# A change to a kernel

A Trainium2 kernel in raw Bass for eight cores. Each change is traced through the code before it is run; then its result is given, and at the end why.

## The inputs

From the reference program:

~~~python
D_MODEL = 1024
BATCH = 8
SEQ = 4096
DEPTH = 1
DEC_BATCH = 32
DEC_SEQ = 32
PAST_LEN = 2048
CHUNK = 64
N_PAST_CHUNKS = 8
N_BAND = N_PAST_CHUNKS + 1
D_CONV = D_MODEL // 2
D_ATT = D_MODEL - D_CONV
HEAD_DIM = 64
N_HEADS = D_ATT // HEAD_DIM
CONV_W = 3
REL_CLIP = 128
N_REL = 2 * REL_CLIP + 1
D_PLE = 256
EPS = 1e-6
SPLITS = (D_CONV, D_CONV, D_CONV, D_CONV, D_ATT, D_ATT, D_ATT, D_ATT)
D_IN = sum(SPLITS)
def setup_inputs(seed: int = 0) -> dict:
    key = jax.random.key(seed)
    ks = jax.random.split(key, 20)
    kv_win = min(N_PAST_CHUNKS * CHUNK, PAST_LEN)
    f32 = jnp.float32
    nrm = lambda k, shape, s: jax.random.normal(k, shape, f32) * s
    return {
        "x_prompt": nrm(ks[0], (BATCH, SEQ, D_MODEL), 1.0),
        "x_sample": nrm(ks[1], (DEC_BATCH, DEC_SEQ, D_MODEL), 1.0),
        "cache_k": nrm(ks[2], (DEPTH, DEC_BATCH, kv_win, N_HEADS, HEAD_DIM), 1.0),
        "cache_v": nrm(ks[3], (DEPTH, DEC_BATCH, kv_win, N_HEADS, HEAD_DIM), 1.0),
        "state_conv": nrm(ks[4], (DEPTH, DEC_BATCH, CONV_W - 1, D_CONV), 1.0),
        "p_prompt": nrm(ks[5], (DEPTH, BATCH, SEQ, D_PLE), 1.0),
        "p_sample": nrm(ks[6], (DEPTH, DEC_BATCH, DEC_SEQ, D_PLE), 1.0),
        "norm_in": 1.0 + nrm(ks[7], (DEPTH, D_MODEL), 0.02),
        "w_in": nrm(ks[8], (DEPTH, D_MODEL, D_IN), D_MODEL ** -0.5),
        "conv_w": nrm(ks[9], (DEPTH, CONV_W, D_CONV), CONV_W ** -0.5),
        "rel_bias": nrm(ks[10], (DEPTH, N_HEADS, N_REL), 0.5),
        "norm_conv": 1.0 + nrm(ks[11], (DEPTH, D_CONV), 0.02),
        "norm_att": 1.0 + nrm(ks[12], (DEPTH, D_ATT), 0.02),
        "w_out": nrm(ks[13], (DEPTH, D_CONV + D_ATT, D_MODEL), (D_CONV + D_ATT) ** -0.5),
        "ple_norm": 1.0 + nrm(ks[14], (DEPTH, D_MODEL), 0.02),
        "w_ple_gate": nrm(ks[15], (DEPTH, D_MODEL, D_MODEL), D_MODEL ** -0.5),
        "w_ple_proj": nrm(ks[16], (DEPTH, D_PLE, D_MODEL), D_PLE ** -0.5),
        "final_norm": 1.0 + nrm(ks[17], (D_MODEL,), 0.02),
    }
~~~

## The kernel

This version passes the check below. Parts that the changes do not touch are left out, as marked.

~~~python
import numpy as np
from contextlib import ExitStack
import concourse.bass as bass
import concourse.mybir as mybir
from concourse.bass_utils import run_bass_kernel_spmd
F32 = mybir.dt.float32
BF16 = mybir.dt.bfloat16
AF = mybir.ActivationFunctionType
ALU = mybir.AluOpType
D = 1024
NT = 33
SAMPLE = 32
EPS = 1e-6
N_CORES = 8
MASK = -1.0e30
RING = 6
XS = 6
XT = 4
GROUP = 4
NW = 82
CHUNK_OF = [i // 4 if i < 64 else 16 + (i - 64) // 2 for i in range(NW)]
NCHUNK = 25
CAST_BY = [("DVE", "ACT", "DVE", "POOL")[i % 4] if i < 64 else ("ACT", "DVE", "POOL", "DVE")[i % 4] for i in range(NW)]
PLACE = [0, 1, 2, 3, 4, 5] * 2 + [0, 1, 2, 3, 4, 5, 2, 3, 4, 5, 4, 5, 4]
KINDS = ("q", "k", "v", "h", "c", "a", "b", "z")
COL = {"h": 0, "b": 512, "c": 1024, "z": 1536, "q": 2048, "k": 2560, "v": 3072, "a": 3584}
W_IN = {k: 8 * i + 8 for i, k in enumerate(KINDS)}
W_OUT, W_P, W_G = 72, 74, 82
class Engine:
    def __init__(self, e):
        self.e, self.passed = e, {}
    def wait_ge(self, sem, n):
        if n > 0 and self.passed.get(sem.name, 0) < n:
            self.passed[sem.name] = n
            self.e.wait_ge(sem, n)
PERIOD = 26.0
FIRST = {"q": (13.0, 2.6), "k": (21.5, 1.8), "v": (31.0, 1.8), "a": (36.5, 12.0), "h": (46.0, 10.5), "c": (50.0, 10.5), "b": (54.0, 10.5), "z": (58.0, 10.5), "S": (28.5, 14.4), "st": (64.5, 10.5), "wo": (78.0, 10.0), "g": (95.0, 14.0)}
THEN = {"q": 0.0, "k": 3.25, "h": 6.5, "c": 9.75, "v": 13.0, "a": 16.25, "b": 19.5, "z": 22.75, "S": 11.3, "st": 32.0, "wo": 53.5, "g": 70.0}
APART = 3.6, 6.5
AFTER_S = 8.7
SECOND, RAMP = 94.0, 30.0
CAST_DUE = 10.0, 3.2
LOADER = "SP"
LAST = {n: {k: 0.0 for k in ("q", "k", "v", "h", "c", "a", "b", "z", "S", "st", "wo", "g")} for n in (29, 30, 31, 32)}
SLACK = {"x": 2.0, "ystore": 2.0, "Tx": 0.5, "fin": 0.5, "sqx": 0.0, "scx": 0.0, "TP": 0.1, "Tm": 0.0}
LATE = {'x': -26, 'sqx': -17, 'rx': -15, 'scx': -12, 'Tx': -9, 'q': 4.0, 'k': 4.0, 'v': 4.0, 'a': 3.0, 'sa': 4.5, 'h': 4.0, 'u': 4.0, 'b': 5.0, 'z': 3.0, 'sz': 4.5, 'sqc': 9.0, 'y': 2.0, 'sqa': 5.0, 'rd': 3.0, 'rr': 6.0, 'ys': 8.0, 'Ty': 9.0, 'sqm': 7.0, 'rm': 9.0, 'scm': 11.0, 'Tm': 13.0, 'sqf': 12.0, 'rf': 14.0, 'fin': 17.0, 'ystore': 19.0, 'm1': 4.0, 't': 3.0, 'gm': 5.0, 'gx': 7.0, 'm': 1.5, 'e': 3.0, 'TP': 4.0, 'hist': 8.0, 'taps': 8.0, 'pT': -12.0}
AHEAD, LAG, EARLY = 6.0, 0.14, 12.0
LENGTH = {"X": 0.7, "P": 1.79, "S": 0.58, "V": 0.31, "st": 0.12, "wo": 1.75, "g": 1.75, "p": 0.45,
          "sqx": 1.26, "scx": 1.16, "q": 0.6, "k": 0.6, "a": 0.61, "h": 0.6, "z": 0.61, "vf": 0.6, "sqc": 0.66, "sqa": 0.83, "e": 1.0, "sqm": 1.26, "scm": 1.16, "t": 0.6, "sqf": 1.26,
          "xT": 1.25, "mask": 0.4, "sm": 0.35, "tab": 3.0, "v": 0.7, "sa": 0.69, "u": 0.7, "taps": 4.0, "b": 0.7, "sz": 1.42, "m": 0.83, "y": 1.62, "rd": 0.16, "ys": 0.66, "m1": 0.76, "gm": 0.69, "fin": 1.3,
          "rx": 0.95, "hist": 0.2, "rr": 1.2, "rm": 0.95, "gx": 1.29, "rf": 0.95, "pT": 0.63, "gf": 2.9, "ck": 0.6, "cv": 0.6,
          "x": 0.46, "Tx": 1.32, "TP": 1.32, "Ty": 1.32, "Tm": 1.32, "ystore": 0.46, "ko": 0.46, "vo": 0.46, "co": 0.46, "rel": 0.46, "gain": 0.46}
FIXED = {"S": 0.4, "V": 0.1, "e": 0.35, "m": 0.15}
SLOW = (50.0, 1.35), (140.0, 1.12)
TRANSFER = {"L": 3.2, "gain": 1.6, "rel": 1.2, "x": 1.6, "Tx": 2.0, "TP": 1.27, "Ty": 1.0, "Tm": 2.0, "ystore": 1.6, "ko": 0.8, "vo": 0.8, "co": 0.3, "pT": 0.3, "ck": 0.9, "cv": 0.9}
BEFORE, AFTER = 0.6, 1.15
ENGINE = {}
for _e, _names in (("PE", "X P S V st wo g p"), ("ACT", "sqx scx q k a h z vf sqc sqa e sqm scm t sqf"), ("DVE", "xT mask sm tab v sa u taps b sz m y rd ys m1 gm fin"),
                   ("POOL", "rx hist rr rm gx rf pT gf ck cv"), ("SP", "x Tx TP Ty Tm ystore ko vo co")):
    for _n in _names.split():
        ENGINE[_n] = _e
READ_BY = {"q": "q", "k": "k", "v": "v", "a": "sa", "h": "h", "c": "u", "b": "b", "z": "sz", "st": "rd", "wo": "m1", "g": "t", "p": "gm"}
def keeps(n):
    return n >= NT - 5
def kv_index(n):
    return n - (NT - 5)
def tenant(c):
    return max((b for b in range(c) if PLACE[b] == PLACE[c]), default=None)
def due_times(n):
    if n < GROUP:
        t = {k: first + more * n for k, (first, more) in FIRST.items()}
        score, apart, stat, wo, g = t["S"], APART[0], t["st"], t["wo"], t["g"]
    else:
        b = SECOND + RAMP * min(n - GROUP, 2) + PERIOD * max(n - GROUP - 2, 0)
        early = LAST.get(n, {})
# ... lines 76 to 85 left out
def tile_work(n):
    d = due_times(n)
    P = {k: d["P", n, k] for k in KINDS}
    S, V3, st, wo, g = [d["S", n, j] for j in range(4)], d["V", n, 3], d["st", n, 0], d["wo", n, 0], d["g", n, 0]
    Tx = ("X", n - 2, 0) if n < GROUP else ("X", n - 2, 0) if n == GROUP else ("Tx", n - 1, 0)
    work = {
        ("x", n, 0): ([("ystore", n - XS, 0)], P["q"] + LATE["x"]), ("sqx", n, 0): ([("x", n, 0), Tx, ("rx", n - 2, 0)], P["q"] + LATE["sqx"]), ("rx", n, 0): ([("sqx", n, 0)], P["q"] + LATE["rx"]),
        ("scx", n, 0): ([("rx", n, 0)], P["q"] + LATE["scx"]),
        ("q", n, 0): ([("P", n, "q"), ("S", n - XT, 3)], P["q"] + LATE["q"]), ("k", n, 0): ([("P", n, "k"), ("S", n - 2, 3) if n >= RING else None, ("vo", n - 1, 0)], P["k"] + LATE["k"]),
        ("v", n, 0): ([("P", n, "v"), ("V", n - 2, 3) if n >= RING else None], P["v"] + LATE["v"]),
        ("a", n, 0): ([("P", n, "a"), EV], P["a"] + LATE["a"]), ("sa", n, 0): ([("a", n, 0), ("y", n - 2, 0)], P["a"] + LATE["sa"]),
# ... lines 97 to 109 left out
    else:
        work["Tx", n, 0] = ([("scx", n, 0), ("P", n - XT, "z")], P["q"] + LATE["Tx"])
    for h in range(2):
        w, e = d["wo", n, h], d["g", n, h]
        work["m1", n, h] = ([("wo", n, h), ("rr", n, 0)], w + LATE["m1"])
        work["t", n, h] = ([("g", n, h), ("gx", n - 1, h), ("sqf", n - 1, 0)], e + LATE["t"])
        work["gm", n, h] = ([("p", n, h), ("t", n, h)], e + LATE["gm"])
        work["gx", n, h] = ([("gm", n, h), ("scm", n, 0)], e + LATE["gx"])
    for h in range(8):
        j, s = h // 2, S[h // 2] + 0.8 * (h % 2)
        work["m", n, h] = ([("S", n, j)], s + LATE["m"])
        work["e", n, h] = ([("m", n, h)] + [("TP", n - (j < 2), (h - 4) % 8 // 2 * 2 + e) for e in range(2)], s + LATE["e"])
        work["TP", n, h] = ([("e", n, h), ("V", n, j - 2) if j > 1 else ("V", n - 1, j + 2)], s + LATE["TP"])
    if keeps(n):
        work["vf", n, 0] = ([("v", n, 0), ("ko", n, 0)], P["v"] + 6)
        work["ko", n, 0] = ([("k", n, 0)], P["k"] + 5)
        work["vo", n, 0] = ([("vf", n, 0)], P["v"] + 7)
    if n >= NT - 2:
        work["co", n, 0] = ([("hist", n, 0)], P["c"] + 12)
    if n == SAMPLE:
        work["sm", 0, 0] = ([("e", SAMPLE - 1, 7)], S[0])
    return work
EV = "ev"
def cast_before(n):
    return [("W", max(i for i in range(n) if CAST_BY[i] == e), 0) for e in ("DVE", "ACT", "POOL")]
def pe_needs(u):
    what, n, j = u
    if what == "X":
        return [("scx", n, 0), ("xT", n - 2, 0)]
    if what == "P":
        out = [("Tx", n, 0), ("xT", n, 0), ("P", n - 1, j), *cast_before(W_IN[j])]
        out += {"q": [("S", n - XT, 3)], "k": [("S", n - 2, 3)], "v": [("V", n - 2, 3)], "a": [("V", n - 2, 3), ("P", n, "c")], "h": [("P", n - 1, "c")], "c": [("P", n, "h"), ("P", n - 3, "z")], "b": [("P", n, "c"), ("P", n - 1, "z")], "z": [("wo", n - 2, 1)]}.get(j, [])
        if j == "z":
            out += [("P", n, k) for k in KINDS if k != "z"]
        return out
    if what == "S":
        return [("e", n, 2 * j - 1) if j else ("e", n - 1, 7), ("q", n, 0), ("k", n, 0), ("tab", 0, 0), ("mask", 0, 0)] + ([("ck", s, j) for s in range(4)] + [("sm", 0, 0)] if n == SAMPLE else [])
    if what == "V":
        return [("TP", n, 2 * j), ("TP", n, 2 * j + 1), ("v", n, 0), ("V", n, j - 1) if j else ("y", n - 1, 0)] + ([("cv", s, j) for s in range(4)] if n == SAMPLE else [])
    if what == "st":
        return [("sqc", n, 0), ("wo", n - 2, 1)]
    if what == "wo":
        return [("Ty", n, 0), ("sz", n, 0), ("wo", n, 0) if j else ("wo", n - 1, 1), *cast_before(W_OUT)]
    if what == "g":
        return [("Tm", n, 0), ("p", n, 0) if j else ("p", n - 1, 1), ("gx", n - 2, 1), *cast_before(W_G)]
    return [("g", n, j), ("pT", n, 0), *cast_before(W_P)]
def make_plan():
    work = {}
    for n in range(NT):
        for u, due in due_times(n).items():
            work[u] = ("PE", LENGTH[u[0]], pe_needs(u), due, due - AHEAD if n >= GROUP else 0.0)
        for u, (follows, due) in tile_work(n).items():
            work[u] = (ENGINE[u[0]], LENGTH[u[0]], follows, due, due - EARLY if u[0] in ("x", "sqx") and n >= GROUP else 0.0)
# ... lines 163 to 169 left out
        work[u] = ("SP", 0.45, [], i - 40.0, 0.0)
# ... lines 171 to 177 left out
        for what, unit in (("ck", "S"), ("cv", "V")):
# ... lines 179 to 184 left out
    free = {"PE": 2.0, "ACT": 2.5, "DVE": 6.6, "POOL": 5.8, "SP": 1.0}
    orders, end, start, turns, uses = {e: [] for e in free}, {}, {}, [], []
    count, followers, ready = {}, {}, {e: [] for e in free}
    for u, (engine, _, follows, *_) in work.items():
        names = {f for f in follows if f is not None and f != EV and f in work}
        count[u] = len(names)
        for f in names:
            followers.setdefault(f, []).append(u)
        if not names:
            ready[engine].append(u)
    rings, coming, left, clock = {"SP": [], "ACT": [], "POOL": []}, [], {}, 0.0
    def length(u):
        t, f = work[u][1], FIXED.get(u[0])
        if f is not None and u[1] < GROUP:
            t = f + (t - f) * (u[1] + 1) / 5
        if u[0] == "TP" or work[u][0] != "PE":
            return t
        return t * next((more for until, more in SLOW if free["PE"] < until), 1.0)
    def landed(u, t):
        end[u] = t
        for f in followers.get(u, ()):
            count[f] -= 1
            if not count[f]:
                ready[work[f][0]].append(f)
    def transfers(until):
# ... lines 210 to 212 left out
        if busy:
            t = min(t, clock + len(busy) * min(left[r[0]] for r in busy))
        if t > until or t == 1e9:
            return False
        for r in busy:
            left[r[0]] -= (t - clock) / len(busy)
        clock = max(clock, t)
        for r in busy:
            if left[r[0]] < 1e-6:
                u = r.pop(0)
                landed(u, t + AFTER + (1.4 if u[0] == "pT" else 0.0))
        while coming and coming[0][0] <= t:
            _, u = coming.pop(0)
            left[u] = TRANSFER[u[0]] * (min(u[1] + 1, 5) / 5 if u[0] == "TP" else 1.0)
            rings[work[u][0]].append(u)
        return True
    def at(u):
        engine, _, follows, _, early = work[u]
        t = max([free[engine], early] + [end[f] + (0.0 if work[f][0] == engine else LAG) + SLACK.get(u[0], 0.0) for f in follows if f in end])
        if u[0] in ("P", "st", "wo", "g", "p") and len(turns) >= 3:
            before = turns[-3]
            reads = [(READ_BY[before[2] if before[0] == "P" else before[0]], before[1], 0 if before[0] in ("P", "st") else before[2])]
            if before[0] == "P" and before[2] == "v" and keeps(before[1]):
                reads.append(("vf", before[1], 0))
            for r in reads:
                if r not in end:
                    return None
                t = max(t, end[r] + LAG)
        if EV in follows and len(uses) >= 2:
            n, k = uses[-2]
            r = ({"a": "sa", "h": "u", "z": "sz"}[k], n, 0)
            if r not in end:
                return None
            t = max(t, end[r] + LAG)
        return t
    while sum(map(len, orders.values())) < len(work):
        best = None
        for engine, units in ready.items():
# ... lines 251 to 258 left out
        t, engine, u = best
# ... lines 260 to 262 left out
        free[engine] = t + length(u)
# ... lines 264 to 275 left out
ORDERS, START, END, TURNS, EV_USES = make_plan()
PE_ORDER, ACT_ORDER, DVE_ORDER, POOL_ORDER, SP_ORDER = (ORDERS[e] for e in ("PE", "ACT", "DVE", "POOL", "SP"))
TURN_NO = {u: i for i, u in enumerate(TURNS)}
EV_NO = {u: i for i, u in enumerate(EV_USES)}
def keys_from(n):
    return 128 * max(0, 4 - n)
def key_pieces(n):
    out = []
    for b in range(keys_from(n) // 128, 5):
        r = ((n - 4 + b) % RING) * 128
        if out and out[-1][0] + out[-1][1] == 128 * b and out[-1][2] + out[-1][1] == r and 128 * b != 512:
            out[-1][1] += 128
        else:
            out.append([128 * b, 128, r])
    return out
CHUNKS = ((0, 0, 576), (64, 64, 640))
def half_of(n):
    return n % 2 if n < GROUP else 0
def build_program():
    nc = bass.Bass("TRN2", target_bir_lowering=False, dynamic_dma_scratch_size=4096)
    di = lambda n, s: nc.dram_tensor(n, s, F32, kind="ExternalInput").ap()
    do = lambda n, s: nc.dram_tensor(n, s, F32, kind="ExternalOutput").ap()
    xa = di("xa", [NT * 128, 1024]); pa = di("pa", [NT, 128, 256])
    ck = di("ck", [4, 128, 2048]); cv = di("cv", [4, 128, 2048])
# ... lines 300 to 304 left out
    with es:
        sbt = lambda n, s, d: es.enter_context(nc.sbuf_tensor(n, s, d))
# ... lines 307 to 310 left out
        T = sbt("T", [128, 4, 2, 192], BF16)
        KT = sbt("KT", [128, 4, RING * 128], BF16)
        V = sbt("V", [128, RING, 512], BF16)
        KC = sbt("KC", [128, 2, 2048], BF16)
        VC = sbt("VC", [128, 2, 2048], BF16)
        QT = sbt("QT", [128, XT, 4, 128], BF16)
# ... lines 317 to 325 left out
        Pe = sbt("Pe", [128, 2, 2, 640], BF16)
        PT = sbt("PT", [128, 2, 2, 5, 128], BF16)
# ... lines 328 to 331 left out
        pT = sbt("pT", [128, 2, 2, 128], BF16)
        gf = sbt("gf", [128, 1024], F32)
        sqc = sbt("sqc", [128, 512], BF16)
# ... lines 335 to 349 left out
        scores_ps = es.enter_context(nc.psum_tensor("scores", [128, 2, 1024], F32))
        pv_ps = es.enter_context(nc.psum_tensor("pv", [128, 512], F32))
        banks = [es.enter_context(nc.psum_tensor(f"bk{i}", [128, 512], F32)) for i in range(3)]
# ... lines 353 to 355 left out
        sem = lambda n: es.enter_context(nc.semaphore(n))
# ... lines 357 to 368 left out
        s_S, s_max, s_exp, s_rc, s_PV, s_pvd, s_y32, s_sqa, s_ys, s_yT = (sem("a_" + n) for n in ("S", "max", "exp", "rc", "PV", "pvd", "y32", "sqa", "ys", "yT"))
        s_PT = [sem(f"a_PT{i}") for i in range(2)]
# ... lines 371 to 378 left out
        PE, ACT, DVE, POOL, SP = (Engine(x) for x in (nc.tensor, nc.scalar, nc.vector, nc.gpsimd, nc.sync))
        T_, S_, V_, G_, Y_ = nc.tensor, nc.scalar, nc.vector, nc.gpsimd, nc.sync
# ... lines 381 to 386 left out
        def place_of(c):
            k = PLACE[c]
            if k < 4:
                return (Wout, Wg)[k // 2][:, 4 * (k % 2):4 * (k % 2) + 4, :].rearrange("p a b -> p (a b)").bitcast(F32)
            return (KC, VC)[k - 4][:].rearrange("p a b -> p (a b)").bitcast(F32)
        def stage(i):
            c = CHUNK_OF[i]
            k, width = i - CHUNK_OF.index(c), 512 if i < 64 else 1024
            return place_of(c)[:, width * k:width * k + width]
        def wait_weights(E, n):
            E.wait_ge(s_wact, CAST_BY[:n].count("ACT"))
            E.wait_ge(s_wdve, CAST_BY[:n].count("DVE"))
            E.wait_ge(s_wpool, CAST_BY[:n].count("POOL"))
        def load(E, c):
            if tenant(c) is not None:
                wait_weights(E, NW - CHUNK_OF[::-1].index(tenant(c)))
            E.e.dma_start(out=place_of(c), in_=wa[128 * c:128 * c + 128, :]).then_inc(s_wst[PLACE[c]], 16)
        def landing(i):
            c = CHUNK_OF[i]
            return s_wst[PLACE[c]], 16 * PLACE[:c + 1].count(PLACE[c])
        def ev_of(n, k):
            return ev[:, EV_NO[n, k] % 2, :]
        def wait_ev(E, n, k):
            i = EV_NO[n, k] - 2
            if i >= 0:
                b, kind = EV_USES[i]
                E.wait_ge({"a": s_a, "h": s_u, "z": s_yc}[kind], b + 1)
        def bank_of(unit):
            return banks[TURN_NO[unit] % 3]
# ... lines 416 to 430 left out
        def x_turn(n):
            return (n - GROUP) // 2 + 1
        def pe_program():
            def transpose_x(n):
                PE.wait_ge(s_scx, n + 1)
                PE.wait_ge(s_g32, 3)
                PE.wait_ge(s_xTd, n - 1)
                for d in range(8):
                    i = T_.matmul(scores_ps[:, n % 2, 128 * d:128 * d + 128], lhsT=xsb[:, n % 2, 128 * d:128 * d + 128], rhs=ident, start=True, stop=True, skip_group_check=True)
                i.then_inc(s_X, 1)
# ... lines 441 to 459 left out
            def scores(n, j):
                PE.wait_ge(s_q, n + 1)
                PE.wait_ge(s_k, n + 1)
                PE.wait_ge(s_exp, 2 * (4 * n + j))
                if n in (0, SAMPLE):
                    PE.wait_ge(s_mask, 2 if n else 1)
# ... lines 466 to 468 left out
                Q = QT[:, n % XT, j, :]
# ... lines 470 to 483 left out
                else:
# ... lines 485 to 492 left out
                    for w in range(2):
                        for p, a, b in ((0, 384, 512), (64, 512, 640), (0, 512, 576), (64, 448, 512)):
                            for e in range(2):
                                if a >= keys_from(n):
                                    t, r = a - 384 - p, slice(64 * e, 64 * e + 64)
                                    i = T_.matmul(scores_ps[p:p + 64, e, a:b], lhsT=both[r], rhs=T[r, j, w, t:t + b - a], start=False, stop=(w == 1), skip_group_check=True, tile_position=(64 * e, p))
                i.then_inc(s_S, 1)
            def products(n, j):
                PE.wait_ge(s_PT[j % 2], 32 * ((4 * n + j) // 2 + 1))
                PE.wait_ge(s_v, n + 1)
                PE.wait_ge(s_pvd, n)
                if n == SAMPLE:
                    PE.wait_ge(s_cv[j % 2], 64 * (j // 2 + 1))
                for e in range(2):
                    c = 128 * j + 64 * e
                    if n == SAMPLE:
                        for t in range(4):
                            for s in range(4):
                                T_.matmul(pv_ps[32 * s:32 * s + 32, c:c + 64], lhsT=PT[:, j % 2, e, t, 32 * s:32 * s + 32], rhs=VC[:, j % 2, 512 * s + 128 * t + 64 * e:512 * s + 128 * t + 64 * e + 64],
                                          start=(t == 0), stop=False, skip_group_check=True, tile_position=(0, 32 * s))
                        i = T_.matmul(pv_ps[:, c:c + 64], lhsT=PT[:, j % 2, e, 4, :], rhs=V[:, n % RING, c:c + 64], start=False, stop=True, skip_group_check=True)
                    else:
                        b0 = keys_from(n) // 128
                        for b in range(b0, 5):
                            i = T_.matmul(pv_ps[:, c:c + 64], lhsT=PT[:, j % 2, e, b, :], rhs=V[:, (n - 4 + b) % RING, c:c + 64],
                                          start=(b == b0), stop=(b == 4), skip_group_check=True)
                i.then_inc(s_PV, 1)
            def statistics(n):
                wait_turn(("st", n, 0))
                bank = bank_of(("st", n, 0))
                PE.wait_ge(s_sqc, n + 1)
                for j in range(4):
                    i = T_.matmul(bank[:, 0:1], lhsT=sqc[:, 128 * j:128 * j + 128], rhs=ones[:, 0:1], start=(j == 0), stop=(j == 3), skip_group_check=True)
                i.then_inc(s_st, 1)
            def out_project(n, h):
                wait_turn(("wo", n, h))
                bank = bank_of(("wo", n, h))
                if n == 0:
                    wait_weights(PE, W_OUT)
                PE.wait_ge(s_yc, n + 1)
                for j in range(4):
                    T_.matmul(bank[:], lhsT=yc[:, n % 2, 128 * j:128 * j + 128], rhs=Wout[:, j, 512 * h:512 * h + 512], start=(j == 0), stop=False)
                PE.wait_ge(s_yT, 16 * (n + 1))
                for j in range(4):
                    i = T_.matmul(bank[:], lhsT=yaT[:, n % 2, j, :], rhs=Wout[:, 4 + j, 512 * h:512 * h + 512], start=False, stop=(j == 3))
                i.then_inc(s_wo, 1)
            def gate(n, h):
                wait_turn(("g", n, h))
                bank = bank_of(("g", n, h))
                if n == 0:
                    wait_weights(PE, W_G)
                PE.wait_ge(s_mT, 16 * (n + 1))
                for d in range(8):
                    i = T_.matmul(bank[:], lhsT=xs1T[:, n % 2, d, :], rhs=Wg[:, d, 512 * h:512 * h + 512], start=(d == 0), stop=(d == 7))
                i.then_inc(s_g, 1)
            def embed(n, h):
                wait_turn(("p", n, h))
                bank = bank_of(("p", n, h))
                if n == 0:
                    wait_weights(PE, W_P)
                PE.wait_ge(s_pT[n % 2], 16 * (n // 2 + 1))
                for c in range(2):
                    i = T_.matmul(bank[:], lhsT=pT[:, n % 2, c, :], rhs=Wp[:, c, 512 * h:512 * h + 512], start=(c == 0), stop=(c == 1))
                i.then_inc(s_p, 1)
# ... lines 557 to 574 left out
        def act_program():
            def cast(i):
                dst, gain, d = weights[i]
                ACT.wait_ge(*landing(i))
                if gain == "p":
                    S_.mul(out=dst, in_=stage(i), mul=0.5).then_inc(s_wact, 1)
                else:
                    ACT.wait_ge(s_g32, 2)
                    if gain in "yg":
                        wait_weights(ACT, 64 if gain == "y" else W_OUT)
                    g = {"q": gq, "in": gin, "y": gy, "g": gple}[gain]
                    S_.activation(out=dst, in_=stage(i), func=AF.Copy, scale=g[:, d:d + 1]).then_inc(s_wact, 1)
            def square_x(n):
                ACT.wait_ge(s_x[n % XS], 16 * (n // XS + 1))
                if n <= GROUP:
                    ACT.wait_ge(s_X, n - 1)
                else:
                    ACT.wait_ge(s_xT[(n - 1) % 2], 16 * x_turn(n - 1))
                ACT.wait_ge(s_rx, n - 1)
                ACT.wait_ge(s_cst, 2)
                S_.activation(out=xsb[:, half_of(n)], in_=xr[:, n % XS, :], func=AF.Square, accum_out=st[:, n % 2, 0:1]).then_inc(s_sqx, 1)
            def scale_x(n):
                ACT.wait_ge(s_rx, n + 1)
                ACT.wait_ge(s_sqx, n + 1)
                S_.activation(out=xsb[:, half_of(n)], in_=xr[:, n % XS, :], func=AF.Copy, scale=st[:, n % 2, 1:2]).then_inc(s_scx, 1)
            def queries(n):
                ACT.wait_ge(s_P["q"], n + 1)
                ACT.wait_ge(s_S, 4 * (n - XT + 1))
                S_.copy(out=QT[:, n % XT], in_=bank_of(("P", n, "q"))[:].rearrange("p (j t) -> p j t", t=128)).then_inc(s_q, 1)
            def keys(n):
                ACT.wait_ge(s_P["k"], n + 1)
                if n >= RING:
                    ACT.wait_ge(s_S, 4 * (n - 1))
                bank = bank_of(("P", n, "k"))
                c = 128 * (n % RING)
                S_.copy(out=KT[:, :, c:c + 128], in_=bank[:].rearrange("p (j t) -> p j t", t=128)).then_inc(s_k, 1)
                if keeps(n):
                    ACT.wait_ge(s_vo, 16 * kv_index(n))
                    S_.copy(out=kvst, in_=bank[:]).then_inc(s_kf, 1)
            def values_full(n):
                if keeps(n):
                    ACT.wait_ge(s_v, n + 1)
                    ACT.wait_ge(s_ko, 16 * (kv_index(n) + 1))
                    S_.copy(out=kvst, in_=bank_of(("P", n, "v"))[:]).then_inc(s_vf, 1)
            def tanh_a(n):
                ACT.wait_ge(s_P["a"], n + 1)
                wait_ev(ACT, n, "a")
                S_.activation(out=ev_of(n, "a"), in_=bank_of(("P", n, "a"))[:], func=AF.Tanh, scale=0.5).then_inc(s_ta, 1)
            def copy_h(n):
                ACT.wait_ge(s_P["h"], n + 1)
                wait_ev(ACT, n, "h")
                S_.copy(out=ev_of(n, "h"), in_=bank_of(("P", n, "h"))[:]).then_inc(s_h, 1)
            def tanh_z(n):
                ACT.wait_ge(s_P["z"], n + 1)
                wait_ev(ACT, n, "z")
                S_.activation(out=ev_of(n, "z"), in_=bank_of(("P", n, "z"))[:], func=AF.Tanh, scale=0.5).then_inc(s_tz, 1)
            def square_conv(n):
                ACT.wait_ge(s_yc, n + 1)
                ACT.wait_ge(s_X, GROUP)
                ACT.wait_ge(s_st, n)
                S_.activation(out=sqc[:], in_=yc[:, n % 2, :], func=AF.Square).then_inc(s_sqc, 1)
            def square_att(n):
                ACT.wait_ge(s_y32, n + 1)
                if n < GROUP:
                    ACT.wait_ge(s_X, GROUP)
                else:
                    ACT.wait_ge(s_ys, n)
                junk = xsb[:, 1, 0:512] if n < GROUP else y32[:, (n + 1) % 2].bitcast(BF16)[:, 0:512]
                S_.activation(out=junk, in_=y32[:, n % 2], func=AF.Square, accum_out=st[:, n % 2, 8:9]).then_inc(s_sqa, 1)
            def exponential(n, h):
                j, e = h // 2, h % 2
                lo = keys_from(n)
                ACT.wait_ge(s_max, 8 * n + h + 1)
                ACT.wait_ge(s_PT[j % 2], 32 * ((4 * n + j) // 2))
                ACT.wait_ge(s_cst, 2)
                S_.activation(out=Pe[:, j % 2, e, lo:640], in_=scores_ps[:, e, lo:640], func=AF.Exp, bias=nm[:, n % 2, h:h + 1],
                              accum_out=su[:, n % 2, h:h + 1]).then_inc(s_exp, 1)
            def square_m(n):
                ACT.wait_ge(s_m1, 2 * n + 2)
                ACT.wait_ge(s_mT, 16 * n)
                S_.activation(out=x1b, in_=xr[:, n % XS, :], func=AF.Square, accum_out=st[:, n % 2, 2:3]).then_inc(s_sqm, 1)
            def scale_m(n):
                ACT.wait_ge(s_rm, n + 1)
                ACT.wait_ge(s_sqm, n + 1)
                S_.activation(out=x1b, in_=xr[:, n % XS, :], func=AF.Copy, scale=st[:, n % 2, 3:4]).then_inc(s_scm, 1)
            def tanh_g(n, h):
                ACT.wait_ge(s_g, 2 * n + h + 1)
                ACT.wait_ge(s_gx, 2 * n + h - 1)
                ACT.wait_ge(s_sqf, n)
                S_.activation(out=gt[:, h], in_=bank_of(("g", n, h))[:], func=AF.Tanh, scale=0.5).then_inc(s_gt, 1)
            def square_f(n):
                ACT.wait_ge(s_gx, 2 * n + 2)
                S_.activation(out=gt[:, 0].bitcast(BF16), in_=xr[:, n % XS, :], func=AF.Square, accum_out=st[:, n % 2, 4:5]).then_inc(s_sqf, 1)
# ... lines 668 to 704 left out
        def dve_program():
            def cast(i):
                dst, gain, d = weights[i]
                DVE.wait_ge(*landing(i))
                if gain == "p":
                    V_.tensor_scalar(out=dst, in0=stage(i), scalar1=0.5, scalar2=None, op0=ALU.mult).then_inc(s_wdve, 1)
                    return
                DVE.wait_ge(s_g32, 2)
                if gain in "yg":
                    wait_weights(DVE, 64 if gain == "y" else W_OUT)
                g = {"q": gq, "in": gin, "y": gy, "g": gple}[gain]
                V_.tensor_scalar(out=dst, in0=stage(i), scalar1=g[:, d:d + 1], scalar2=None, op0=ALU.mult).then_inc(s_wdve, 1)
            def copy_x(n):
                DVE.wait_ge(s_X, n + 1)
                V_.tensor_copy(out=xsT[:, n].rearrange("p c t -> p (c t)"), in_=scores_ps[:, n % 2, :]).then_inc(s_xTd, 1)
            def mask():
                DVE.wait_ge(s_xTd, GROUP)
                V_.memset(scores_ps[64:128, :, 0:64], MASK)
                V_.memset(scores_ps[0:64, :, 576:640], MASK).then_inc(s_mask, 1)
            def mask_streams():
                DVE.wait_ge(s_exp, 8 * SAMPLE)
                V_.memset(scores_ps[:, :, 512:640], MASK).then_inc(s_mask, 1)
            def bias_table():
                DVE.wait_ge(s_tab, 16)
                for j in range(4):
                    i = V_.tensor_scalar(out=rst[:, j, :], in0=rst[:, j, :], scalar1=sml[:, 132 + j:133 + j], scalar2=None, op0=ALU.subtract)
                i.then_inc(s_tab2, 1)
                DVE.wait_ge(s_tab2, 1)
                V_.tensor_copy(out=T[:, :, 0, :], in_=rst).then_inc(s_tab2, 1)
                DVE.wait_ge(s_tab2, 2)
                V_.tensor_tensor(out=T[:, :, 1, :], in0=rst, in1=T[:, :, 0, :], op=ALU.subtract).then_inc(s_tab2, 1)
            def values(n):
                DVE.wait_ge(s_P["v"], n + 1)
                if n >= RING:
                    DVE.wait_ge(s_PV, 4 * (n - 1))
                V_.tensor_copy(out=V[:, n % RING, :], in_=bank_of(("P", n, "v"))[:]).then_inc(s_v, 1)
            def silu_a(n):
                DVE.wait_ge(s_ta, n + 1)
                DVE.wait_ge(s_y32, n - 1)
                V_.scalar_tensor_tensor(out=zas[:, n % 2, :], in0=ev_of(n, "a"), scalar=1.0, in1=bank_of(("P", n, "a"))[:], op0=ALU.add, op1=ALU.mult).then_inc(s_a, 1)
            def conv_in(n):
# ... lines 746 to 755 left out
                else:
                    view = lambda a: a.rearrange("p (j t) -> p j t", t=128)
                    V_.tensor_tensor(out=u[:, n % 2, :, 2:130], in0=view(bank[:]), in1=view(h), op=ALU.mult).then_inc(s_u, 1)
            def taps(n):
                if n == SAMPLE:
                    w = u[:, 0].rearrange("p j (s t) -> p j s t", t=34)
# ... lines 762 to 779 left out
            def conv_gate(n):
                DVE.wait_ge(s_P["b"], n + 1)
                DVE.wait_ge(s_taps, n + 1)
                V_.tensor_tensor(out=ca[:], in0=bank_of(("P", n, "b"))[:], in1=ca[:], op=ALU.mult).then_inc(s_b, 1)
            def silu_z(n):
                z = ev_of(n, "z")
                DVE.wait_ge(s_tz, n + 1)
                V_.scalar_tensor_tensor(out=z, in0=z, scalar=1.0, in1=bank_of(("P", n, "z"))[:], op0=ALU.add, op1=ALU.mult).then_inc(s_z, 1)
                DVE.wait_ge(s_z, n + 1)
                DVE.wait_ge(s_b, n + 1)
                DVE.wait_ge(s_wo, 2 * (n - 1))
                DVE.wait_ge(s_sqc, n - 1)
                V_.tensor_tensor(out=yc[:, n % 2, :], in0=z, in1=ca[:], op=ALU.mult).then_inc(s_yc, 1)
            def row_max(n, h):
                j, e = h // 2, h % 2
                DVE.wait_ge(s_S, 4 * n + j + 1)
                DVE.wait_ge(s_exp, 8 * n + h - 16)
                V_.tensor_reduce(out=nm[:, n % 2, h:h + 1], in_=scores_ps[:, e, keys_from(n):640], axis=mybir.AxisListType.X, op=ALU.max, negate=True).then_inc(s_max, 1)
            def attention_out(n):
                DVE.wait_ge(s_exp, 8 * n + 8)
                V_.reciprocal(out=su[:, n % 2, :], in_=su[:, n % 2, :]).then_inc(s_rc, 1)
                DVE.wait_ge(s_PV, 4 * n + 4)
                DVE.wait_ge(s_a, n + 1)
                DVE.wait_ge(s_rc, n + 1)
                DVE.wait_ge(s_ys, n - 1)
                DVE.wait_ge(s_sqa, n)
                heads = lambda a: a.rearrange("p (h f) -> p h f", f=64)
                V_.tensor_tensor(out=heads(y32[:, n % 2]), in0=heads(pv_ps[:]), in1=su[:, n % 2].unsqueeze(2).to_broadcast([128, 8, 64]), op=ALU.mult).then_inc(s_pvd, 1)
                DVE.wait_ge(s_pvd, n + 1)
                V_.tensor_tensor(out=y32[:, n % 2], in0=y32[:, n % 2], in1=zas[:, n % 2], op=ALU.mult).then_inc(s_y32, 1)
            def conv_statistics(n):
                DVE.wait_ge(s_st, n + 1)
                DVE.wait_ge(s_m1, 2 * (n - 1))
                V_.tensor_scalar(out=st[:, n % 2, 6:8], in0=bank_of(("st", n, 0))[:, 0:1].to_broadcast([128, 2]), scalar1=float(2048 * EPS), scalar2=None, op0=ALU.add).then_inc(s_rd, 1)
            def scale_att(n):
                DVE.wait_ge(s_rr, n + 1)
                DVE.wait_ge(s_yT, 16 * n)
                V_.tensor_scalar(out=yb[:], in0=y32[:, n % 2], scalar1=st[:, n % 2, 8:9], scalar2=st[:, n % 2, 7:8], op0=ALU.mult, op1=ALU.mult).then_inc(s_ys, 1)
            def add_out(n, h):
                X = xr[:, n % XS, 512 * h:512 * h + 512]
                DVE.wait_ge(s_wo, 2 * n + h + 1)
                DVE.wait_ge(s_rr, n + 1)
                DVE.wait_ge(s_scx, n + 1)
                V_.scalar_tensor_tensor(out=X, in0=bank_of(("wo", n, h))[:], scalar=st[:, n % 2, 6:7], in1=X, op0=ALU.mult, op1=ALU.add).then_inc(s_m1, 1)
            def final(n):
                X = xr[:, n % XS, :]
                DVE.wait_ge(s_rf, n + 1)
                DVE.wait_ge(s_gx, 2 * n + 2)
                DVE.wait_ge(s_gf32, 1)
                V_.scalar_tensor_tensor(out=X, in0=X, scalar=st[:, n % 2, 5:6], in1=gf[:], op0=ALU.mult, op1=ALU.mult).then_inc(s_fin, 1)
            def gated_embed(n, h):
                DVE.wait_ge(s_p, 2 * n + h + 1)
                DVE.wait_ge(s_gt, 2 * n + h + 1)
                V_.scalar_tensor_tensor(out=gt[:, h], in0=gt[:, h], scalar=1.0, in1=bank_of(("p", n, h))[:], op0=ALU.add, op1=ALU.mult).then_inc(s_gm, 1)
# ... lines 834 to 836 left out
            V_.memset(cst[:, 3:4], 0.5)
            V_.memset(cst[:, 4:5], -0.5)
            V_.memset(cst[:, 5:6], float(2048 * EPS))
            V_.memset(u[:, 0, :, 0:2], 0.0).then_inc(s_cst, 1)
            V_.memset(st[:], 0.0).then_inc(s_cst, 1)
            V_.memset(ident, 0.0).then_inc(s_id, 1)
            DVE.wait_ge(s_small, 16)
            V_.tensor_scalar(out=g32[:, 0:8], in0=sml[:, 0:8], scalar1=32.0, scalar2=None, op0=ALU.mult)
            V_.tensor_scalar(out=g32[:, 8:16], in0=sml[:, 16:24], scalar1=32.0, scalar2=None, op0=ALU.mult)
            V_.tensor_scalar(out=g32[:, 16:24], in0=sml[:, 8:16], scalar1=float(512.0 ** 0.5), scalar2=None, op0=ALU.mult).then_inc(s_g32, 1)
            V_.tensor_scalar(out=gq[:], in0=sml[:, 0:8], scalar1=4.0, scalar2=None, op0=ALU.mult).then_inc(s_g32, 1)
            DVE.wait_ge(s_id, 1)
            for p in (0, 64):
# ... lines 850 to 889 left out
        def pool_program():
            def rsqrt(n, c, done, half, full):
                POOL.wait_ge(done, n + 1)
                G_.tensor_tensor(out=st[:, n % 2, c + 1:c + 2], in0=st[:, n % 2, c:c + 1], in1=cst[:, 0:1], op=ALU.add).then_inc(half, 1)
                POOL.wait_ge(half, n + 1)
                G_.tensor_tensor(out=st[:, n % 2, c + 1:c + 2], in0=st[:, n % 2, c + 1:c + 2], in1=cst[:, 2:3], op=ALU.pow).then_inc(full, 1)
            def rsqrt_branches(n):
                c = st[:, n % 2, 8:9]
                POOL.wait_ge(s_sqa, n + 1)
                G_.tensor_tensor(out=c, in0=c, in1=cst[:, 5:6], op=ALU.add).then_inc(s_ra0, 1)
                POOL.wait_ge(s_ra0, n + 1)
                POOL.wait_ge(s_rd, n + 1)
                G_.tensor_tensor(out=st[:, n % 2, 6:9], in0=st[:, n % 2, 6:9], in1=cst[:, 2:5], op=ALU.pow).then_inc(s_rr, 1)
# ... lines 903 to 917 left out
            def add_embed(n, h):
                X = xr[:, n % XS, 512 * h:512 * h + 512]
                POOL.wait_ge(s_gm, 2 * n + h + 1)
                POOL.wait_ge(s_scm, n + 1)
                G_.tensor_tensor(out=X, in0=X, in1=gt[:, h], op=ALU.add).then_inc(s_gx, 1)
            def final_gain():
                POOL.wait_ge(s_gf, 16)
                G_.tensor_scalar(out=gf[:], in0=gf[:], scalar1=32.0, scalar2=None, op0=ALU.mult).then_inc(s_gf32, 1)
            def load_p(n):
                POOL.wait_ge(s_p, 2 * (n - 1))
                G_.dma_start(out=pT[:, n % 2].rearrange("p c t -> p (c t)"), in_=pa[n]).then_inc(s_pT[n % 2], 16)
            def cache_keys(s, j):
                wait_weights(POOL, NW)
                if j >= 2:
                    POOL.wait_ge(s_S, 4 * SAMPLE + j - 1)
                G_.dma_start(out=KC[:, j % 2, 512 * s:512 * s + 512], in_=ck[j, :, 512 * s:512 * s + 512]).then_inc(s_ck[j % 2], 16)
            def cache_values(s, j):
                wait_weights(POOL, NW)
                if j >= 2:
                    POOL.wait_ge(s_PV, 4 * SAMPLE + j - 1)
                G_.dma_start(out=VC[:, j % 2, 512 * s:512 * s + 512], in_=cv[j, :, 512 * s:512 * s + 512]).then_inc(s_cv[j % 2], 16)
            def cast(i):
                dst, gain, d = weights[i]
                POOL.wait_ge(*landing(i))
                if gain == "p":
                    G_.tensor_scalar(out=dst, in0=stage(i), scalar1=0.5, scalar2=None, op0=ALU.mult).then_inc(s_wpool, 1)
                    return
                POOL.wait_ge(s_g32, 2)
                if gain in "yg":
                    wait_weights(POOL, 64 if gain == "y" else W_OUT)
                g = {"q": gq, "in": gin, "y": gy, "g": gple}[gain]
                G_.tensor_scalar(out=dst, in0=stage(i), scalar1=g[:, d:d + 1], scalar2=None, op0=ALU.mult).then_inc(s_wpool, 1)
# ... lines 950 to 973 left out
        def sp_program():
            def load_x(n):
                k = n % XS
                SP.wait_ge(s_out[k], 16 * (n // XS))
                if n == 0:
                    Y_.dma_start(out=sml[:], in_=small).then_inc(s_small, 16)
                Y_.dma_start(out=xr[:, k, :], in_=xa[128 * n:128 * n + 128, :]).then_inc(s_x[k], 16)
            def transpose_x(n):
                SP.wait_ge(s_scx, n + 1)
                SP.wait_ge(s_P["z"], n - XT + 1)
                Y_.dma_start_transpose(out=xsT[:, n % XT], in_=xsb[:, half_of(n)]).then_inc(s_xT[n % 2], 16)
            def transpose_P(n, h):
                j, e = h // 2, h % 2
                lo = keys_from(n)
                SP.wait_ge(s_exp, 8 * n + h + 1)
                SP.wait_ge(s_PV, 4 * n + j - 1)
                Y_.dma_start_transpose(out=PT[:, j % 2, e, lo // 128:5, :], in_=Pe[:, j % 2, e, lo:640]).then_inc(s_PT[j % 2], 16)
            def transpose_y(n):
                SP.wait_ge(s_ys, n + 1)
                SP.wait_ge(s_wo, 2 * (n - 1))
                Y_.dma_start_transpose(out=yaT[:, n % 2], in_=yb[:]).then_inc(s_yT, 16)
            def transpose_m(n):
                SP.wait_ge(s_scm, n + 1)
                SP.wait_ge(s_g, 2 * (n - 1))
                Y_.dma_start_transpose(out=xs1T[:, n % 2], in_=x1b).then_inc(s_mT, 16)
            def store_y(n):
                SP.wait_ge(s_fin, n + 1)
                Y_.dma_start(out=ya_[128 * n:128 * n + 128, :], in_=xr[:, n % XS, :]).then_inc(s_out[n % XS], 16)
            def store_keys(n):
                SP.wait_ge(s_kf, kv_index(n) + 1)
                Y_.dma_start(out=ko[kv_index(n)], in_=kvst).then_inc(s_ko, 16)
            def store_values(n):
                SP.wait_ge(s_vf, kv_index(n) + 1)
                Y_.dma_start(out=vo[kv_index(n)], in_=kvst).then_inc(s_vo, 16)
            def store_conv(n):
                SP.wait_ge(s_cso, 2 if n == SAMPLE else 1)
                if n == SAMPLE:
                    Y_.dma_start(out=csn, in_=cso[:, 8:40]).then_inc(s_co, 16)
                else:
                    Y_.dma_start(out=cp, in_=cso[:, 0:8]).then_inc(s_co, 16)
            def load_bias():
                Y_.dma_start(out=rst.rearrange("p j x -> p (j x)"), in_=rel).then_inc(s_tab, 16)
            def load_gain():
                Y_.dma_start(out=gf[:], in_=bass.AP(final_norm.tensor, 0, [[0, 128], [1, 1024]])).then_inc(s_gf, 16)
            for what, n, j in SP_ORDER:
                if what == "x":
                    load_x(n)
                elif what == "L":
                    load(SP, n)
                elif what == "rel":
                    load_bias()
                elif what == "gain":
                    load_gain()
                elif what == "Tx":
                    transpose_x(n)
                elif what == "TP":
                    transpose_P(n, j)
                elif what == "Ty":
                    transpose_y(n)
                elif what == "Tm":
                    transpose_m(n)
                elif what == "ystore":
                    store_y(n)
                elif what == "ko":
                    store_keys(n)
                elif what == "vo":
                    store_values(n)
                else:
                    store_conv(n)
            for k in range(XS):
                SP.wait_ge(s_out[k], 16 * len(range(k, NT, XS)))
            SP.wait_ge(s_ko, 16 * 5)
            SP.wait_ge(s_vo, 16 * 5)
            SP.wait_ge(s_co, 32)
        sp_program()
        pool_program()
# ... lines 1050 to 1053 left out
_NC_CACHE = {}
def kernel(x_prompt, x_sample, cache_k, cache_v, state_conv, p_prompt, p_sample, norm_in, w_in, conv_w, rel_bias,
# ... lines 1056 to 1065 left out
    rel = heads[:, :, distance].transpose(1, 2, 0, 3).reshape(128, 768)
    far = np.repeat(heads[:, :, 256].T, 64, axis=0)
    both = np.tile(np.eye(64, dtype=np.float32), (2, 1))
# ... lines 1069 to 1073 left out
    taps = f(conv_w)[0].reshape(3, 4, 128).transpose(2, 1, 0).reshape(128, 12)
# ... lines 1075 to 1089 left out
    R = res.results
# ... lines 1091 to 1093 left out
    ko = [R[c]["ko"].reshape(5, 128, 4, 128).transpose(0, 3, 2, 1).reshape(5, 128, 512) for c in range(N_CORES)]
    vo = [R[c]["vo"].reshape(5, 128, 512) for c in range(N_CORES)]
# ... lines 1096 to 1103 left out
~~~

## The check

Each version is built for the chip and then run in the instruction-level simulator with its race detector on. The run must end, and the outputs must be finite and agree with the reference within bounds. A version can fail by a data race, a semaphore race, a deadlock, NaN or inf, wrong values, a read of memory that it has not written, or a refusal by the build. The simulator fills memory that was never written with NaN and refuses most reads of bytes that still belong to an earlier tile.

## Change 1, to the kernel above

~~~diff
--- before.py
+++ after.py
@@ -42,21 +42,21 @@
 CAST_DUE = 10.0, 3.2
 LOADER = "SP"
 LAST = {n: {k: 0.0 for k in ("q", "k", "v", "h", "c", "a", "b", "z", "S", "st", "wo", "g")} for n in (29, 30, 31, 32)}
-SLACK = {"x": 2.0, "ystore": 2.0, "Tx": 0.5, "fin": 0.5, "sqx": 0.0, "scx": 0.0, "TP": 0.1, "Tm": 0.0}
-LATE = {'x': -26, 'sqx': -17, 'rx': -15, 'scx': -12, 'Tx': -9, 'q': 4.0, 'k': 4.0, 'v': 4.0, 'a': 3.0, 'sa': 4.5, 'h': 4.0, 'u': 4.0, 'b': 5.0, 'z': 3.0, 'sz': 4.5, 'sqc': 9.0, 'y': 2.0, 'sqa': 5.0, 'rd': 3.0, 'rr': 6.0, 'ys': 8.0, 'Ty': 9.0, 'sqm': 7.0, 'rm': 9.0, 'scm': 11.0, 'Tm': 13.0, 'sqf': 12.0, 'rf': 14.0, 'fin': 17.0, 'ystore': 19.0, 'm1': 4.0, 't': 3.0, 'gm': 5.0, 'gx': 7.0, 'm': 1.5, 'e': 3.0, 'TP': 4.0, 'hist': 8.0, 'taps': 8.0, 'pT': -12.0}
+SLACK = {"x": 2.0, "ystore": 2.0, "Tx": 0.5, "fin": 0.5, "sqx": 0.0, "scx": 0.0, "TQ": 0.1, "Tm": 0.0}
+LATE = {'x': -26, 'sqx': -17, 'rx': -15, 'scx': -12, 'Tx': -9, 'q': 4.0, 'k': 4.0, 'v': 4.0, 'a': 3.0, 'sa': 4.5, 'h': 4.0, 'u': 4.0, 'b': 5.0, 'z': 3.0, 'sz': 4.5, 'sqc': 9.0, 'y': 2.0, 'sqa': 5.0, 'rd': 3.0, 'rr': 6.0, 'ys': 8.0, 'Ty': 9.0, 'sqm': 7.0, 'rm': 9.0, 'scm': 11.0, 'Tm': 13.0, 'sqf': 12.0, 'rf': 14.0, 'fin': 17.0, 'ystore': 19.0, 'm1': 4.0, 't': 3.0, 'gm': 5.0, 'gx': 7.0, 'm': 1.5, 'e': 3.0, 'TQ': 4.0, 'hist': 8.0, 'taps': 8.0, 'pT': -12.0}
 AHEAD, LAG, EARLY = 6.0, 0.14, 12.0
 LENGTH = {"X": 0.7, "P": 1.79, "S": 0.58, "V": 0.31, "st": 0.12, "wo": 1.75, "g": 1.75, "p": 0.45,
           "sqx": 1.26, "scx": 1.16, "q": 0.6, "k": 0.6, "a": 0.61, "h": 0.6, "z": 0.61, "vf": 0.6, "sqc": 0.66, "sqa": 0.83, "e": 1.0, "sqm": 1.26, "scm": 1.16, "t": 0.6, "sqf": 1.26,
           "xT": 1.25, "mask": 0.4, "sm": 0.35, "tab": 3.0, "v": 0.7, "sa": 0.69, "u": 0.7, "taps": 4.0, "b": 0.7, "sz": 1.42, "m": 0.83, "y": 1.62, "rd": 0.16, "ys": 0.66, "m1": 0.76, "gm": 0.69, "fin": 1.3,
           "rx": 0.95, "hist": 0.2, "rr": 1.2, "rm": 0.95, "gx": 1.29, "rf": 0.95, "pT": 0.63, "gf": 2.9, "ck": 0.6, "cv": 0.6,
-          "x": 0.46, "Tx": 1.32, "TP": 1.32, "Ty": 1.32, "Tm": 1.32, "ystore": 0.46, "ko": 0.46, "vo": 0.46, "co": 0.46, "rel": 0.46, "gain": 0.46}
+          "x": 0.46, "Tx": 1.32, "TQ": 1.32, "Ty": 1.32, "Tm": 1.32, "ystore": 0.46, "ko": 0.46, "vo": 0.46, "co": 0.46, "rel": 0.46, "gain": 0.46}
 FIXED = {"S": 0.4, "V": 0.1, "e": 0.35, "m": 0.15}
 SLOW = (50.0, 1.35), (140.0, 1.12)
-TRANSFER = {"L": 3.2, "gain": 1.6, "rel": 1.2, "x": 1.6, "Tx": 2.0, "TP": 1.27, "Ty": 1.0, "Tm": 2.0, "ystore": 1.6, "ko": 0.8, "vo": 0.8, "co": 0.3, "pT": 0.3, "ck": 0.9, "cv": 0.9}
+TRANSFER = {"L": 3.2, "gain": 1.6, "rel": 1.2, "x": 1.6, "Tx": 2.0, "TQ": 1.7, "Ty": 1.0, "Tm": 2.0, "ystore": 1.6, "ko": 0.8, "vo": 0.8, "co": 0.3, "pT": 0.3, "ck": 0.9, "cv": 0.9}
 BEFORE, AFTER = 0.6, 1.15
 ENGINE = {}
 for _e, _names in (("PE", "X P S V st wo g p"), ("ACT", "sqx scx q k a h z vf sqc sqa e sqm scm t sqf"), ("DVE", "xT mask sm tab v sa u taps b sz m y rd ys m1 gm fin"),
-                   ("POOL", "rx hist rr rm gx rf pT gf ck cv"), ("SP", "x Tx TP Ty Tm ystore ko vo co")):
+                   ("POOL", "rx hist rr rm gx rf pT gf ck cv"), ("SP", "x Tx TQ Ty Tm ystore ko vo co")):
     for _n in _names.split():
         ENGINE[_n] = _e
 READ_BY = {"q": "q", "k": "k", "v": "v", "a": "sa", "h": "h", "c": "u", "b": "b", "z": "sz", "st": "rd", "wo": "m1", "g": "t", "p": "gm"}
@@ -118,8 +118,9 @@
     for h in range(8):
         j, s = h // 2, S[h // 2] + 0.8 * (h % 2)
         work["m", n, h] = ([("S", n, j)], s + LATE["m"])
-        work["e", n, h] = ([("m", n, h)] + [("TP", n - (j < 2), (h - 4) % 8 // 2 * 2 + e) for e in range(2)], s + LATE["e"])
-        work["TP", n, h] = ([("e", n, h), ("V", n, j - 2) if j > 1 else ("V", n - 1, j + 2)], s + LATE["TP"])
+        work["e", n, h] = ([("m", n, h)] + [("TQ", n - (j < 2), (j - 2) % 4)], s + LATE["e"])
+        if h % 2:
+            work["TQ", n, j] = ([("e", n, h - 1), ("e", n, h), ("V", n, j - 2) if j > 1 else ("V", n - 1, j + 2)], s + LATE["TQ"])
     if keeps(n):
         work["vf", n, 0] = ([("v", n, 0), ("ko", n, 0)], P["v"] + 6)
         work["ko", n, 0] = ([("k", n, 0)], P["k"] + 5)
@@ -145,7 +146,7 @@
     if what == "S":
         return [("e", n, 2 * j - 1) if j else ("e", n - 1, 7), ("q", n, 0), ("k", n, 0), ("tab", 0, 0), ("mask", 0, 0)] + ([("ck", s, j) for s in range(4)] + [("sm", 0, 0)] if n == SAMPLE else [])
     if what == "V":
-        return [("TP", n, 2 * j), ("TP", n, 2 * j + 1), ("v", n, 0), ("V", n, j - 1) if j else ("y", n - 1, 0)] + ([("cv", s, j) for s in range(4)] if n == SAMPLE else [])
+        return [("TQ", n, j), ("v", n, 0), ("V", n, j - 1) if j else ("y", n - 1, 0)] + ([("cv", s, j) for s in range(4)] if n == SAMPLE else [])
     if what == "st":
         return [("sqc", n, 0), ("wo", n - 2, 1)]
     if what == "wo":
@@ -197,7 +198,7 @@
         t, f = work[u][1], FIXED.get(u[0])
         if f is not None and u[1] < GROUP:
             t = f + (t - f) * (u[1] + 1) / 5
-        if u[0] == "TP" or work[u][0] != "PE":
+        if work[u][0] != "PE":
             return t
         return t * next((more for until, more in SLOW if free["PE"] < until), 1.0)
     def landed(u, t):
@@ -223,12 +224,12 @@
                 landed(u, t + AFTER + (1.4 if u[0] == "pT" else 0.0))
         while coming and coming[0][0] <= t:
             _, u = coming.pop(0)
-            left[u] = TRANSFER[u[0]] * (min(u[1] + 1, 5) / 5 if u[0] == "TP" else 1.0)
+            left[u] = TRANSFER[u[0]]
             rings[work[u][0]].append(u)
         return True
     def at(u):
         engine, _, follows, _, early = work[u]
-        t = max([free[engine], early] + [end[f] + (0.0 if work[f][0] == engine else LAG) + SLACK.get(u[0], 0.0) for f in follows if f in end])
+        t = max([free[engine], early] + [end[f] + (0.0 if work[f][0] == engine else LAG) + (SLACK.get(u[0], 0.0) if u[1] >= GROUP else 0.0) for f in follows if f in end])
         if u[0] in ("P", "st", "wo", "g", "p") and len(turns) >= 3:
             before = turns[-3]
             reads = [(READ_BY[before[2] if before[0] == "P" else before[0]], before[1], 0 if before[0] in ("P", "st") else before[2])]
@@ -498,7 +499,7 @@
                                     i = T_.matmul(scores_ps[p:p + 64, e, a:b], lhsT=both[r], rhs=T[r, j, w, t:t + b - a], start=False, stop=(w == 1), skip_group_check=True, tile_position=(64 * e, p))
                 i.then_inc(s_S, 1)
             def products(n, j):
-                PE.wait_ge(s_PT[j % 2], 32 * ((4 * n + j) // 2 + 1))
+                PE.wait_ge(s_PT[j % 2], 16 * ((4 * n + j) // 2 + 1))
                 PE.wait_ge(s_v, n + 1)
                 PE.wait_ge(s_pvd, n)
                 if n == SAMPLE:
@@ -645,7 +646,7 @@
                 j, e = h // 2, h % 2
                 lo = keys_from(n)
                 ACT.wait_ge(s_max, 8 * n + h + 1)
-                ACT.wait_ge(s_PT[j % 2], 32 * ((4 * n + j) // 2))
+                ACT.wait_ge(s_PT[j % 2], 16 * ((4 * n + j) // 2))
                 ACT.wait_ge(s_cst, 2)
                 S_.activation(out=Pe[:, j % 2, e, lo:640], in_=scores_ps[:, e, lo:640], func=AF.Exp, bias=nm[:, n % 2, h:h + 1],
                               accum_out=su[:, n % 2, h:h + 1]).then_inc(s_exp, 1)
@@ -840,6 +841,7 @@
             V_.memset(u[:, 0, :, 0:2], 0.0).then_inc(s_cst, 1)
             V_.memset(st[:], 0.0).then_inc(s_cst, 1)
             V_.memset(ident, 0.0).then_inc(s_id, 1)
+            V_.memset(Pe[:], 0.0)
             DVE.wait_ge(s_small, 16)
             V_.tensor_scalar(out=g32[:, 0:8], in0=sml[:, 0:8], scalar1=32.0, scalar2=None, op0=ALU.mult)
             V_.tensor_scalar(out=g32[:, 8:16], in0=sml[:, 16:24], scalar1=32.0, scalar2=None, op0=ALU.mult)
@@ -982,12 +984,10 @@
                 SP.wait_ge(s_scx, n + 1)
                 SP.wait_ge(s_P["z"], n - XT + 1)
                 Y_.dma_start_transpose(out=xsT[:, n % XT], in_=xsb[:, half_of(n)]).then_inc(s_xT[n % 2], 16)
-            def transpose_P(n, h):
-                j, e = h // 2, h % 2
-                lo = keys_from(n)
-                SP.wait_ge(s_exp, 8 * n + h + 1)
+            def transpose_P(n, j):
+                SP.wait_ge(s_exp, 8 * n + 2 * j + 2)
                 SP.wait_ge(s_PV, 4 * n + j - 1)
-                Y_.dma_start_transpose(out=PT[:, j % 2, e, lo // 128:5, :], in_=Pe[:, j % 2, e, lo:640]).then_inc(s_PT[j % 2], 16)
+                Y_.dma_start_transpose(out=PT[:, j % 2].rearrange("p e b t -> p (e b) t"), in_=Pe[:, j % 2].rearrange("p e k -> p (e k)")).then_inc(s_PT[j % 2], 16)
             def transpose_y(n):
                 SP.wait_ge(s_ys, n + 1)
                 SP.wait_ge(s_wo, 2 * (n - 1))
@@ -1026,7 +1026,7 @@
                     load_gain()
                 elif what == "Tx":
                     transpose_x(n)
-                elif what == "TP":
+                elif what == "TQ":
                     transpose_P(n, j)
                 elif what == "Ty":
                     transpose_y(n)
~~~

### Trace

1. Diff, hunk by hunk.
- Constants: the `"TP"` keys in `SLACK`, `LATE`, `LENGTH`, `TRANSFER` and the `ENGINE` list become `"TQ"`; the transfer estimate becomes 1.7.
- `tile_work`: `e` follows one `("TQ", n - (j < 2), (j - 2) % 4)`; one `TQ` per head pair follows both `e` units and an earlier `V`.
- `pe_needs`: `V` follows `("TQ", n, j)`.
- `length` and `transfers`: the `TP` special cases go.
- `at`: slack applies only where `u[1] >= GROUP`.
- `products` and `exponential`: `s_PT[j % 2]` counts go from 32 to 16 per use.
- DVE start: new `V_.memset(Pe[:], 0.0)` with no increment.
- `transpose_P(n, j)`: one DMA transpose of the pair, all columns, into `PT[:, j % 2]`.
- SP dispatch: `"TQ"` replaces `"TP"`.

2. Names. `work["TQ", n, j]` is created at h = 1, 3, 5, 7 with j = h // 2 = 0..3. Every lookup needed has the new key: `LATE["TQ"]`, `LENGTH`, `TRANSFER`, `ENGINE["TQ"] = "SP"`. Could a follower still name `TP`? The printed followers in `e` and `V` are both renamed. Parts of `make_plan`, `tile_work` and `transfers` are left out, so a use there cannot be checked. `length` now returns t for everything off the PE; `TP` was on SP, so that branch gave the same value. `u[1]` is an integer in all the units printed, so `u[1] >= GROUP` is a comparison of integers.

3. Plan followers against the real waits. Let m = 4n + j. `e` at j = 0 follows TQ(n-1, 2), at j = 1 TQ(n-1, 3), at j = 2 TQ(n, 0), at j = 3 TQ(n, 1). That is TQ of m - 2 each time, which `exponential` waits for. `TQ` at j = 0 follows V(n-1, 2) and at j = 3 follows V(n, 1), again m - 2. The code waits `SP.wait_ge(s_PV, 4 * n + j - 1)`, meaning m - 1 products completed, the last being m - 2. For m = 0 and 1 the values are -1 and 0, which `Engine.wait_ge` skips. For n = 0 the `follows` entries from tile -1 are filtered by `f in work`.

4. Can the new wait on both exponentials close a loop? TQ(m) needs e(2m) and e(2m+1). Each of those needs S(m), its row maximum, and TQ(m-2). S(m) needs the exponentials of m - 1, which need TQ(m-3). V(m) needs TQ(m). Every edge leads to a smaller m or an earlier stage. Real S waits `s_exp >= 2 * (4n + j)`, an exponential of m - 1, with no transpose of m in it. Nothing printed makes e(2m+1) wait for a transpose of its own pair. The orders come from `make_plan`, which places a unit only when the units it follows have ended, and these waits appear there. No cycle follows.

5. Semaphore counts by hand. `s_PT[0]` gets 16 for m = 0, 2, 4, ...; `s_PT[1]` for m = 1, 3, 5, ....
- m = 0: `exponential` waits 16 * 0, the transpose adds 16, `products` waits 16 * 1.
- m = 2: `exponential` waits 16, products 32.
- m = 18 (n = 4, j = 2): `exponential` waits 144 and products 160; transposes 0, 2, ..., 16 number nine, giving 144.
- m = 131 (n = 32, j = 3): `exponential` waits 16 * 65 = 1040, products 1056.
Could two transfers on one semaphore mix their increments? The Trainium skill's DMA page warns that a count can be filled by a later transfer when two in flight share a semaphore. Transpose m waits `s_exp >= 2m + 2`, and those exponentials waited for the full count of m - 2 on the same semaphore. One transfer per parity is in flight, so each wait has only one meaning.

6. Reuse of `Pe` and `PT`. Exponentials of m overwrite `Pe[:, j % 2]` only after TQ(m-2) has completed, by the wait above. That single transfer now reads both e halves, and its completion covers both. TQ(m) overwrites `PT[:, j % 2]` after `s_PV` counts products m - 2; this includes the blocks below `keys_from(n)` that formerly stayed unwritten. No printed reader uses those bytes: for n < 4, `products` runs `range(b0, 5)`, which is b = 4 at n = 0, and b = 3, 4 at n = 1.

7. Shapes. `Pe[:, j % 2]` is [128, 2, 640] and merges to [128, 1280], being contiguous. `PT[:, j % 2]` is [128, 2, 5, 128] and becomes [128, 10, 128]. Column block c = 5e + b covers columns 640e + 128b to +128, and out block c is `PT[:, j % 2, e, b, :]`. This is the block `products` takes for head e and key block b. Does the larger operand break a transpose rule? The skill's DMA page asks for two-byte data, SBUF destination, partitions a multiple of 16 and 32-byte alignment, on SP or ACT: bf16, 128 partitions, slot stride 1280 * 2 = 2560 bytes, issued from `nc.sync`. The form equals that of `Tx` with 8 blocks, now 10. The page names no block limit that 10 would exceed.

8. Who writes `Pe` columns 0 to lo for n < 4? At n = 0, lo = 512; at n = 1, 384; n = 2, 256; n = 3, 128. The exponential writes only lo to 640, so without help the transpose would read unwritten bytes. The new memset writes all [128, 2, 2, 640], both parities and both halves, with 0.0. Since lo falls with n, columns below the current lo are still zero. From n = 4, lo = 0 and all 640 are written each time.

9. Is that memset ordered with ACT and SP, having no `then_inc`? It sits on DVE ahead of every `row_max`, each of which does `.then_inc(s_max, 1)`. `exponential` waits `s_max >= 8n + h + 1`, so it starts after a later DVE instruction completed. The skill's PSUM page describes the VectorE queue as strict FIFO and engine-attached increments as firing on completion. The pipe warning concerns a following DVE instruction that reads fresh data; the next DVE neighbours touch `g32` and `sml`, not `Pe`. Between it and the first `row_max` stand waits such as `s_small`, `s_id` and `s_X`. SP then waits `s_exp`, which follows `s_max`. The write, the overwrite and the DMA read are in a chain.

10. Aliases. `rst`, `ident`, `x1b` and `kvst` are used as views whose definitions are left out. `square_conv` waits `s_X >= GROUP` before writing `sqc`, which suggests `ident` lies there rather than in `Pe`. Whether `rst`, loaded by SP without a wait, shares bytes with `Pe` is not printed, so it cannot be charged as a race; it stays the open uncertainty.

11. Transpose streams. The skill says that two transposing streams corrupt each other. `Tx`, `TQ`, `Ty` and `Tm` are all issued by SP; `load_p` and the cache loads on Pool are plain copies. The stream stays single. The slack change in `at` moves issue times only; the code of the waits is kept.

12. Weighing. The counts, the block mapping, both buffer reuses and the zero columns all close on printed lines. The riskiest new access is the transpose reading `Pe` columns below lo at n = 0 to 3; it is closed by `V_.memset(Pe[:], 0.0)` with `ACT.wait_ge(s_max, 8 * n + h + 1)` and `SP.wait_ge(s_exp, 8 * n + 2 * j + 2)`. A hidden alias of `Pe` is the residual risk. The forecast is a pass.

Verdict before the run: it passes the check (chance of passing: 84 in 100).

### Result

The version passed the check.

## Why change 1 passed

A near version read memory that it had not written, or went out of bounds:

~~~text
RuntimeError: Attempt to read data for sbuf tensor Pe (id: 25) accessed memory that's partially uninitialized
~~~

From that version to this one:

~~~diff
--- before.py
+++ after.py
@@ -842,4 +842,5 @@
             V_.memset(st[:], 0.0).then_inc(s_cst, 1)
             V_.memset(ident, 0.0).then_inc(s_id, 1)
+            V_.memset(Pe[:], 0.0)
             DVE.wait_ge(s_small, 16)
             V_.tensor_scalar(out=g32[:, 0:8], in0=sml[:, 0:8], scalar1=32.0, scalar2=None, op0=ALU.mult)
~~~

The whole-pair transpose now reads every column: `in_=Pe[:, j % 2].rearrange("p e k -> p (e k)")`, 1280 per partition. `exponential` still writes only `Pe[:, j % 2, e, lo:640]`, with `lo` 512, 384, 256 and 128 for n = 0 to 3. In the kernel before the change the transpose read only `lo:640`, which protected it.

`V_.memset(Pe[:], 0.0)` now supplies the columns below `lo`, in both slots and both halves. The near version differs by that line alone, and its message, "sbuf tensor Pe (id: 25) accessed memory that's partially uninitialized", names the tensor. The reader is likely the first pair transpose at n = 0, where 512 of 640 columns in each half are unwritten. The deciding rule is the checker's: it refuses a DMA transpose's read of unwritten bytes.

The memset has no increment of its own. Order comes from the strict FIFO of VectorE (the Trainium skill's PSUM page), then `row_max` raising `s_max`, the exponential waiting on it, and the transpose waiting for `8 * n + 2 * j + 2` on `s_exp`.

The zeros reach only `PT` blocks that `range(b0, 5)` leaves out. `lo` never rises, so later tiles only widen the written range. Halved counts, 16 per pair, match one DMA per pair.

The trace in hindsight. The forecast was right. One statement in step 11 is false: the slack change does not move "issue times only". The times that `at` returns decide which unit `make_plan` places next, so they can also change the instruction order in `ORDERS` and the bank turns in `TURNS`. The code of the waits is kept, and the run covers the orders that resulted. Step 8 decided it: it found the unwritten columns below `lo` for n = 0 to 3 and the memset that fills them, exactly what the near run confirms. Step 9 supplied the order through `s_max` and `s_exp`.

Step 2 left possible `TP` uses in omitted planning code open; the completed build and run show no fault from one, though `f in work` would drop a stale name in a `follows` list silently. Step 10 rested on omitted alias definitions and a guess about where `ident` lies; the pass shows no failure from an alias in the simulator, but does not print the layout. Behaviour on a chip: not run.

To carry over. When several partial DMA transposes are merged into one full-width transpose, compare the columns read with those the producer writes on the earliest tiles. Then find the line that fills the rest and the semaphore chain that orders it before the read.
